# A change to a kernel

A Trainium2 kernel in Tile. Each change is traced through the code before it is run; then its result is given, and at the end why.

## The inputs

From the reference program:

~~~python
D_MODEL = 1024
BATCH = 1
SEQ = 512
DEPTH = 1
HEAD_DIM = 64
N_RWKV_HEADS = 8
RWKV_WIDTH = N_RWKV_HEADS * HEAD_DIM
DECAY_LORA = 64
AAA_LORA = 64
GATE_LORA = 128
GN_EPS = 64e-5
N_Q_HEADS = 8
N_KV_HEADS = 2
Q_PER_KV = N_Q_HEADS // N_KV_HEADS
ATTN_WIDTH = N_Q_HEADS * HEAD_DIM
KV_WIDTH = N_KV_HEADS * HEAD_DIM
WINDOW = 128
BLOCK = 128
RWKV_COLS = 3 * RWKV_WIDTH + DECAY_LORA + AAA_LORA + GATE_LORA
ATTN_COLS = ATTN_WIDTH + 2 * KV_WIDTH
IN_COLS = RWKV_COLS + ATTN_COLS
MIX_WIDTH = RWKV_WIDTH + ATTN_WIDTH
D_FF = 2816
NORM_EPS = 1e-5
kernel_name = 'hymba_rwkv7_swa_sink_macaron'
_first_inputs = setup_inputs
_narrow_inputs = setup_inputs
~~~

The reference program's inputs, by name, type and shape:

~~~text
x: float32 [1, 512, 1024]
norm_ffn1: float32 [1, 1024]
ffn1_gate: float32 [1, 1024, 2816]
ffn1_up: float32 [1, 1024, 2816]
ffn1_down: float32 [1, 2816, 1024]
norm_mix: float32 [1, 1024]
w_in: float32 [1, 1024, 2560]
b_in_attn: float32 [1, 768]
rwkv_shift_mix: float32 [1, 1792]
rwkv_w0: float32 [1, 512]
rwkv_w2: float32 [1, 64, 512]
rwkv_a0: float32 [1, 512]
rwkv_a2: float32 [1, 64, 512]
rwkv_g2: float32 [1, 128, 512]
rwkv_k_k: float32 [1, 512]
rwkv_k_a: float32 [1, 512]
rwkv_r_k: float32 [1, 8, 64]
rwkv_ln_w: float32 [1, 512]
rwkv_ln_b: float32 [1, 512]
attn_sinks: float32 [1, 8]
w_out: float32 [1, 1024, 1024]
norm_ffn2: float32 [1, 1024]
ffn2_gate: float32 [1, 1024, 2816]
ffn2_up: float32 [1, 1024, 2816]
ffn2_down: float32 [1, 2816, 1024]
norm_final: float32 [1024]
~~~

## The kernel

This version passes the check below. Parts that the changes do not touch are left out, as marked.

~~~python
import math
from contextlib import ExitStack
import concourse.bass as bass
import concourse.tile as tile
from concourse import mybir
F32 = mybir.dt.float32
F32R = mybir.dt.float32r
AF = mybir.ActivationFunctionType
ALU = mybir.AluOpType
AX = mybir.AxisListType
P = 128
S = 512
D = 1024
ND = D // P
F = 2816
NF = F // P
C = 64
NC = S // C
# ... lines 19 to 23 left out
LATE = ("wa", "gl", "k0", "r0", "k1")
PE, ACT, DVE = mybir.EngineType.PE, mybir.EngineType.Activation, mybir.EngineType.DVE
POOL, SP = mybir.EngineType.Pool, mybir.EngineType.SP
# ... lines 27 to 36 stand in the diff
         (("pre", 4), "normalize", "norm_mix", (6, 7)),
         (("side", 2), "lora", 0), (("side", 3), "lora", 1), (("side", 4), "lora", 2), (("side", 5), "lora", 3),
         (("side", 13), "bk_nat", 0), (("side", 14), "bk_nat", 1), (("side", 15), "bk_nat", 2), (("side", 16), "bk_nat", 3),
         (("post", 10), "prep_bonus", 0), (("post", 13), "prep_bonus", 1), (("post", 14), "prep_bonus", 2), (("post", 15), "prep_bonus", 3)]
OUTW = 4
MAN1 = {PE, POOL, SP}
STEPS = dict(z="chain_z", zd="evac_z", u="chain_u", uv="evac_uv", ud="evac_ud", s="chain_s", n="state", o="chain_o", oe="evac_o",
             v="values", ve="evac_v", b="below", sc="scores", m="scores_max", w="weigh", we="weigh_end", wa="weigh_act", wd="weigh_dve",
             t="turn", te="evac_t", a="apply", ah="att_high", al="att_low", av="attn_values", vn="evac_vn", bp="bonus", bo="bonus_out",
# ... lines 46 to 51 left out
w.3.0 n.1.1 z.2 w.3.1 gb.2 b.3 te.2 sc.4 we.3 wd.3.1 g.0 zd.2 m.4.0 wa.3.0 u.2 m.4.1 ge.0 t.3 ah.1 uv.2 w.4.0 sc.6 al.1
gb.0 ud.2 s.2 w.4.1 m.6.0 o.2 a.2 n.2.0 oe.2 v.3 ah.2 we.4 te.3 n.2.1 z.3 m.6.1 wa.4.0 b.4 ve.3 al.2 sc.5 wd.4.1 zd.3
w.6.0 u.3 m.5.0 a.3 w.6.1 uv.3 t.4 m.5.1 ah.3 ud.3 s.3 we.6 te.4 al.3 o.3 n.3.0 sc.7 w.5.0 n.3.1 z.4 wa.6.0 m.7.0 b.5
w.5.1 wd.6.1 a.4 m.7.1 zd.4 t.6 oe.3 we.5 ah.4 wd.5.1 w.7.0 u.4 al.4 bp.1 uv.4 te.6 g.1 wd.5.0 w.7.1 bo.1 t.5 ud.4
we.7 s.4 wd.7.0 te.5 o.4 wd.7.1 a.6 oe.4 n.4.0 ge.1 a.5 n.4.1 ah.6 q.1 t.7 al.6 ah.5 b.6 wh.0 gb.1 z.5 al.5 te.7 var.1 ux
wl.0 q.0 a.7 zd.5 var.0 u.5 ah.7 wo.1.0 wh.1 al.7 uv.5 ns.1 s.5 ud.5 wl.1 ht.1 o.5 wo.1.1 n.5.0 oe.5 q.2 n.5.1 z.6 mg.1
b.7 wo.3.0 zd.6 var.2 xa.1 u.6 ns.0 wo.3.1 uv.6 ns.2 ud.6 s.6 xa.3 mh.1 o.6 n.6.0 ht.0 oe.6 ht.2 n.6.1 wo.0.0 mg.2 z.7
mg.0 mh.2 wo.0.1 zd.7 ml.2 mh.0 u.7 ml.1 wh.2 wo.2.0 xa.0 ud.7 wl.2 o.7 wo.2.1 oe.7 ml.0 q.3 wo.5.0 var.3 wh.3 xa.2
wl.3 wo.5.1 wo.4.0 xa.5 ns.3 wo.7.0 ht.3 wo.4.1 mg.3 wo.7.1 wh.4 xa.4 mh.3 wl.4 wo.6.0 ml.3 wo.6.1 xa.7 xa.6
"""
# ... lines 62 to 69 stand in the diff
class Ring:
    def __init__(self, pool, name, n, dt, cols=1024):
        self.t = pool.tile([P, n, cols], dt, tag=name, name=name, bufs=1)
        self.n, self.i = n, 0
    def next(self, c=None):
        t = self.t[:, self.i % self.n]
        self.i += 1
        return t.rearrange("p (k c) -> p k c", c=c) if c else t
class Stream:
    def __init__(self, net, tag, wu, wg, wd):
        self.net, self.nc, self.tag = net, net.nc, tag
        self.pieces, self.raw, self.parts, self.his = [], {}, {}, {}
        self.loaded, self.highs, self.lows = 0, 0, 0
        self.rings = {}
        def add(kind, c, m, idx, nk, n, block):
            p = Piece()
            p.kind, p.c, p.m, p.idx, p.nk, p.n, p.block, p.q = kind, c, m, idx, nk, n, block, len(self.pieces)
            self.pieces.append(p)
        rows = lambda w, r0, nk, c0, n: w[0, r0:r0 + nk * P, c0:c0 + n].rearrange("(k p) c -> p k c", p=P)
        for c in range(6):
            n = min(S, F - c * S)
            nk = 1024 // n
            for m in PRODUCTS:
                for idx in range(4 // nk):
# ... lines 94 to 103 stand in the diff
        return self.rings[k]
    def group(self, pc):
# ... lines 106 to 116 stand in the diff
        self.nc.gpsimd.dma_start(self.raw[pc.kind, pc.c, pc.idx, b], pc.block(i, j), accum_op=ALU.add)
    def add_here(self, pc, b, other):
        a, o = (self.raw[pc.kind, pc.c, pc.idx, x] for x in (b, other))
        self.nc.vector.tensor_tensor(a, a, o, ALU.add)
    def loads(self, upto, by=None):
# ... lines 122 to 138 stand in the diff
            self.his[pc.q] = raw, hi
            self.highs += 1
    def low(self, q):
        while self.lows <= min(q, len(self.pieces) - 1):
            pc = self.pieces[self.lows]
            raw, hi = self.his[pc.q]
            lo = self.ring("lo", LO, F32R).next(pc.n)[:, :pc.nk]
            self.nc.vector.tensor_tensor(lo, raw, hi.bitcast(F32), ALU.subtract)
            self.parts[pc.q] = hi, lo
# ... lines 148 to 157 stand in the diff
        self.low(q)
class Net:
    def __init__(self, ctx, tc, I, out):
        self.tc = tc; self.nc = tc.nc; self.I = I; self.out = out
        pool = lambda **k: ctx.enter_context(tc.tile_pool(**k))
        self.cp = pool(name="const", bufs=1)
        self.sm = pool(name="small", bufs=4)
        self.wp = pool(name="weights", bufs=2)
        self.t8 = pool(name="t8", bufs=1)
        self.t4 = pool(name="t4", bufs=T4)
# ... lines 168 to 172 left out
        self.ds, self.D = {}, {}
        self.dram = pool(name="dram", bufs=1, space=bass.MemoryType.DRAM)
        self.ps = pool(name="ps", bufs=4, space=bass.MemoryType.PSUM)
    def tile2(self, name, shape=(P, S), dt=F32):
        return self.t2.tile(list(shape), dt, tag="t2", name=name)
    def long2(self, name, shape=(P, S), dt=F32):
        return self.l2.tile(list(shape), dt, tag="l2", name=name)
    def tile4(self, name, shape=(P, 2, S), dt=F32):
        return self.t4.tile(list(shape), dt, tag="t4", name=name)
    def extra4(self, tag, name, shape=(P, 2, S), dt=F32):
        return self.x4.tile(list(shape), dt, tag=tag, name=name, bufs=3 if tag == "sc" else 2)
    def tile8(self, name, shape=(P, 4, S), dt=F32):
        return self.t8.tile(list(shape), dt, tag="t8", name=name)
    def psum(self, name, shape=(P, S)):
        return self.ps.tile(list(shape), F32, tag="ps", name=name)
    def psum2(self, name, shape=(P, 2, S)):
        return self.ps.tile(list(shape), F32, tag="ps2", name=name, bufs=2)
    def small(self, name, n, kind=""):
        return self.sm.tile([P, n], F32, tag=f"s{n}{kind}", name=name)
# ... lines 192 to 199 left out
    def consts(self):
        nc, I = self.nc, self.I
        cp = self.cp
        self.pack = cp.tile([P, PACK0], F32, name="pack0")
        self.used = 0
        self.ident = self.const(P)
        nc.gpsimd.memset(self.ident, 1.0)
        nc.gpsimd.affine_select(out=self.ident, in_=self.ident, compare_op=ALU.is_equal, fill=0.0, base=0,
                                pattern=[[-1, P]], channel_multiplier=1)
        self.ones = self.const(1)
        nc.gpsimd.memset(self.ones, 1.0)
        self.mhalf = self.const(32)
        nc.gpsimd.memset(self.mhalf, -0.5)
        raw = cp.tile([ND, P], F32, name="gain1_rows")
        nc.scalar.dma_start(raw, I["norm_ffn1"].rearrange("o (n p) -> (o n) p", p=P))
        self.gain1_rows = raw
    def first_gain(self):
        nc = self.nc
        pt = self.tp("gain1_ps", (P, S))
        nc.tensor.transpose(pt[:, :ND], self.gain1_rows, self.ident[:ND, :ND])
        self.gain1 = self.const(ND)
        nc.vector.tensor_copy(self.gain1, pt[:, :ND])
    def vectors(self):
        nc, I, cp = self.nc, self.I, self.cp
        rows = []
        def add(name, n, src, dst=None):
            rows.append((name, n, src, dst))
# ... lines 227 to 239 left out
        self.col = {}
        r = 0
        for name, k, src, dst in rows:
# ... lines 243 to 246 left out
        pt = self.tp("vec_ps", (P, S))
        nc.tensor.transpose(pt[:, :n], raw, self.ident[:n, :n])
        self.vec = self.const(n)
        nc.vector.tensor_copy(self.vec, pt[:, :n])
    def consts_mix(self):
# ... lines 252 to 286 left out
        nc.gpsimd.dma_start(self.sink, I["attn_sinks"].to_broadcast([P, 8]))
    def v(self, name, j):
        c = self.col[name] + j
        return self.vec[:, c:c + 1]
# ... lines 291 to 331 stand in the diff
        nc.vector.memset(z, 0.0)
        a = self.small("warm_a", 1)
        nc.scalar.activation(a, z[:, 0:1], AF.Copy)
        pt = self.psum("warm_ps")
        for i in range(WARM):
            nc.tensor.matmul(pt, z[:, 0:P], z, start=True, stop=True)
    def split_act(self, name, src, gain):
        nc = self.nc
        t = self.tile4("h_" + name, dt=F32R)
        if gain is None:
            nc.scalar.activation(t[:, 0], src, AF.Copy)
            nc.vector.tensor_tensor(t[:, 1], src, t[:, 0].bitcast(F32), ALU.subtract)
        else:
# ... lines 345 to 356 stand in the diff
        self.nms = self.small("nms", 4, "nms")
        nc.vector.tensor_scalar(self.nms, self.ms, -1.0, None, ALU.mult)
    def stats_spread(self):
        nc = self.nc
        pb = self.psum("rstd_ps")
        for t in range(4):
            nc.tensor.transpose(pb[:, t * P:(t + 1) * P], self.ms[:, t:t + 1].to_broadcast([P, P]), self.ident)
        self.rstd = self.tile2("rstd")
        nc.scalar.activation(self.rstd, pb, AF.Copy)
# ... lines 366 to 370 left out
    def want_high(self, i):
        name, srcs = self.plan.pop(0)
        raw, n = self.weights_load(name, srcs)
        hi, lo = (self.wp.tile([P, 8, P], F32R, tag="o" + x, name=f"{x}_{name}", bufs=OUTW) for x in ("hi", "lo"))
        self.nc.scalar.activation(hi, raw, AF.Copy)
        self.half = name, raw, hi, lo
    def want_low(self, i):
        name, raw, hi, lo = self.half
# ... lines 379 to 383 left out
    def take(self, name):
        if not self.ready:
            self.want()
        got, w = self.ready.pop(0)
        assert got == name, (got, name)
        return w
    def weights(self, name, srcs):
        raw, n = self.weights_load(name, srcs)
        if name.startswith("be"):
            hi, lo = (self.tile4(f"{c}_{name}", (P, 8, P), F32R) for c in ("hi", "lo"))
        else:
            if name[0] == "o":
                hi, lo = (self.wp.tile([P, 8, P], F32R, tag="o" + x, name=f"{x}_{name}", bufs=OUTW) for x in ("hi", "lo"))
            else:
                hi, lo = (self.wsplit.next(P) for x in range(2))
# ... lines 399 to 406 left out
        for dst, src in srcs:
# ... lines 408 to 423 left out
        self.plan = []
        add = lambda name, srcs: self.plan.append((name, srcs))
# ... lines 426 to 434 left out
        for src in range(2):
# ... lines 436 to 440 left out
    def mm3(self, ps, w, k, a, first, last):
        nc = self.nc
        hi, lo = w
        ah, al = a if isinstance(a, list) else (a[:, 0], a[:, 1])
        nc.tensor.matmul(ps, hi[:, k], ah, start=first, stop=False)
        nc.tensor.matmul(ps, hi[:, k], al, start=False, stop=False)
        nc.tensor.matmul(ps, lo[:, k], ah, start=False, stop=last)
    def cols(self, w, c0, n=P):
        return w[0, :, c0:c0 + n].rearrange("(k p) c -> p k c", p=P)
# ... lines 450 to 456 stand in the diff
        return self.ps.tile(list(shape), F32, tag="tp", name=name, bufs=2)
    def operand_turn(self, x, t, h, gain):
        nc = self.nc
        pt = self.tp(f"xt{self.ftag}{t}{h}")
        for j in range(4):
            nc.tensor.transpose(pt[:, j], x[:, h * S + j * P:h * S + (j + 1) * P], self.ident)
        g = gain[:, 4 * h:4 * h + 4].unsqueeze(2).to_broadcast([P, 4, P])
        nc.vector.tensor_tensor(self.xg[t // 2][h][:, :, (t % 2) * P:(t % 2 + 1) * P], pt, g, ALU.mult)
    def operand_sum(self, m, eng=None):
        eng = eng or self.nc.gpsimd
        (a11, a12), (a21, a22) = self.xg
        if m == "M7":
            self.s3 = self.f.tile([P, 4, 256], F32, tag="s3", name=f"s3{self.ftag}", bufs=1)
            eng.tensor_tensor(self.s3, a11, a21, ALU.subtract)
        elif m == "M6":
            eng.tensor_tensor(a21, a22, a21, ALU.subtract)
            eng.tensor_tensor(a11, a11, a21, ALU.add)
        elif m == "M3":
            eng.tensor_tensor(a12, a11, a12, ALU.subtract)
    def operand_split(self, m, t=None):
        (a11, a12), (a21, a22) = self.xg
        src = {"M1": a11, "M7": None, "M2": a12, "M6": a11, "M5": a21, "M3": a12, "M4": a22}[m]
# ... lines 479 to 485 stand in the diff
            src, hi, lo = src[:, :, ts], hi[:, :, ts], lo[:, :, ts]
        self.signed_split(src, hi, lo, m == "M6")
    def signed_split(self, src, hi, lo, negative):
        nc = self.nc
        if negative:
            nc.scalar.activation(hi, src, AF.Copy, scale=-1.0)
            nc.vector.scalar_tensor_tensor(lo, src, -1.0, hi.bitcast(F32), ALU.mult, ALU.subtract)
        else:
            nc.scalar.activation(hi, src, AF.Copy)
            nc.vector.tensor_tensor(lo, src, hi.bitcast(F32), ALU.subtract)
    def acc(self, name):
        return self.ps.tile([P, S], F32, tag="acc", name=name, bufs=6)
    def ffn(self, tag):
        st = self.b if tag == "b" else self.a
        self.due = []
        self.banks = {}
        self.hT = {}
        self.temps = {}
        self.gtr = Ring(self.f, "gt" + tag, 8, F32, S)
        if tag == "a":
            self.xN = self.new_rows()
# ... lines 507 to 513 stand in the diff
            if pc.kind == "gu":
                self.gu_step(st, pc)
            else:
                self.down_step(st, pc)
# ... lines 518 to 523 stand in the diff
            if q == b:
# ... lines 525 to 544 stand in the diff
        hi, lo = self.A[m]
        pieces = [p for p in st.group(pc)]
        both = len(pieces) == 1
        for i in (0, 1) if both else (pc.idx,):
            b = self.bank(f"{tag}{c}", m, i)[:, :pc.n]
            ts = slice(i * P, i * P + P)
            first, last = m in ("M1", "M7", "M2"), m in ("M3", "M4", "M2")
            k = 0
            for p in pieces:
                bh, bl = st.parts[p.q]
# ... lines 555 to 559 left out
    def mm3w(self, ps, ah, al, bh, bl, first, last):
        mm = self.nc.tensor.matmul
        mm(ps, ah, bh, start=first, stop=False, skip_group_check=True)
        mm(ps, al, bh, start=False, stop=False, skip_group_check=True)
        mm(ps, ah, bl, start=False, stop=last, skip_group_check=True)
    def bank(self, unit, m, i):
        b = {"M1": "X", "M6": "X", "M5": "X", "M3": "X", "M7": "Q", "M4": "Q", "M2": "Y"}[m]
        if m in ("M1", "M7", "M2"):
            self.banks[b, i] = self.acc(f"{b}{unit}_{i}")
        return self.banks[b, i]
    def gt(self, name):
        return self.gtr.next()
    def gu_post(self, st, pc, m, c, i):
        nc = self.nc
# ... lines 574 to 580 stand in the diff
        if m == "M2":
            nc.vector.tensor_tensor(T["M1", i], Y, T["M1", i], ALU.add)
        if m == "M5":
            g = T["M5", i]
            nc.vector.tensor_tensor(g, Q, g, ALU.add)
            nc.scalar.activation(g, g, AF.Silu, scale=nms[1])
        if m == "M3":
            g = self.gt(f"sg{u}")[:, :n]
            nc.scalar.activation(g, X, AF.Silu, scale=nms[0])
            h = T.pop(("M1", i))
            nc.vector.scalar_tensor_tensor(h, h, ms[0], g, ALU.mult, ALU.mult)
            self.due.append((pc.q + 2, lambda: self.hidden_turn(st, c, i, h, n)))
        if m == "M4":
            h = T.pop(("M6", i))
            nc.vector.tensor_tensor(h, Q, h, ALU.add)
            nc.vector.scalar_tensor_tensor(h, h, ms[1], T.pop(("M5", i)), ALU.mult, ALU.mult)
            self.due.append((pc.q + 2, lambda: self.hidden_turn(st, c, i + 2, h, n)))
    def hidden_turn(self, st, c, t, h, n):
# ... lines 599 to 704 stand in the diff
            self.nf = self.f.tile([P, D], F32, tag="nf", name="nf", bufs=1)
# ... lines 706 to 716 stand in the diff
            self.z[t] = self.f.tile([P, D], F32, tag="z", name=f"z{t}", bufs=4)
        hs = slice(h * S, h * S + S)
        x, ss = self.xN[t][:, hs], self.fs[t]
        nc.scalar.activation(self.f.tile([P, D], F32, tag="sq", name=f"fsq{t}{h}", bufs=1)[:, :S], x, AF.Square, accum_out=ss[:, h:h + 1])
        nc.vector.tensor_tensor(self.z[t][:, hs], x, self.nf[:, hs], ALU.mult)
    def last_row(self, t, h):
        nc = self.nc
        ss, z = self.fs[t], self.z[t]
        o = ss[:, 2:3]
        nc.vector.tensor_scalar(o, ss[:, 1 - h:2 - h], 1.0 / D, 1e-5, ALU.mult, ALU.add)
        nc.vector.scalar_tensor_tensor(o, ss[:, h:h + 1], 1.0 / D, o, ALU.mult, ALU.add)
        nc.gpsimd.tensor_tensor(o, o, self.mhalf[:, 0:1], ALU.pow)
        for k in range(2):
            zh = z[:, k * S:(k + 1) * S]
            if k == 0:
                nc.vector.tensor_scalar(zh, zh, o, None, ALU.mult)
            else:
# ... lines 734 to 742 stand in the diff
            self.nc.gpsimd.dma_start(self.xd[t], self.xN[t])
    def unspill(self):
        self.xN = self.new_rows()
# ... lines 746 to 752 stand in the diff
        for k in range(ND):
            self.mm3(pt, w, k, (self.xh if name in LATE else self.xn)[k], k == 0, k == ND - 1)
        return pt
    def shift(self, name, m, pt, keep=False):
        nc = self.nc
        if name in LATE:
            p = self.tile2("p_" + name)
# ... lines 760 to 763 left out
        nc.scalar.activation(o, p, AF.Copy, scale=self.omix[:, m:m + 1])
        nc.vector.scalar_tensor_tensor(o[:, 1:], p[:, :S - 1], self.v("mix", m), o[:, 1:], ALU.mult, ALU.add)
        return o
    def attn_in(self, name, pt, bias, o=None):
        nc = self.nc
        if o is None:
            o = self.kept() if "a" in KEEP else self.long2("at_" + name)
        nc.scalar.activation(o, pt, AF.Identity, bias=bias)
        return o
    def normalize(self, gain, ms):
        nc = self.nc
# ... lines 775 to 781 stand in the diff
            pt = self.psum(f"{name}{p}")
            cs = slice(p * P, (p + 1) * P)
            nc.tensor.matmul(pt, w[:, cs], x, start=True, stop=False)
            nc.tensor.matmul(pt, self.low[r, cs], x[r], start=False, stop=True)
            return pt
        pw = product("lw", slice(0, 64), self.w2, self.hw)
        s = self.keep("w", f"rate{p}")
        nc.scalar.activation(s, pw, AF.Sigmoid, bias=self.v("rwkv_w0", p))
        pa = product("la", slice(64, 128), self.a2, self.ha)
# ... lines 791 to 796 left out
        self.w2, self.a2, self.low, self.hw, self.ha = (lw(n) for n in ("w2", "a2", "low", "hw", "ha"))
        for i, (hi, src) in enumerate(((self.w2, I["rwkv_w2"][0]), (self.a2, I["rwkv_a2"][0]))):
# ... lines 799 to 805 left out
        self.L, self.Pd, self.Pi, self.rb, self.kk, self.knb, self.kn, self.rn = {}, {}, {}, {}, {}, {}, {}, {}
# ... lines 807 to 846 left out
    def prep(self, p):
# ... lines 848 to 853 left out
        kk = self.tile2(f"kk{p}")
# ... lines 855 to 860 left out
        nc.scalar.activation(a, a, AF.Identity, scale=self.v("rwkv_k_a", p), bias=self.oka[:, p:p + 1])
# ... lines 862 to 902 left out
        A = self.extra4("su", "Arel", (P, 32, 32))
# ... lines 904 to 939 left out
        py = self.psum("py", (P, 16, 32))
# ... lines 941 to 967 left out
        pt = self.bps[p] = self.psum(f"bonus{p}")
        self.bon[p] = self.rT[p]
        nc.tensor.matmul(pt, self.blk, self.bon[p], start=True, stop=True)
# ... lines 971 to 977 left out
        pt = self.gps[p] = self.psum(f"g_ps{p}")
# ... lines 979 to 984 left out
    def mixer(self):
# ... lines 986 to 1012 left out
        self.xn = []
        names = [n for n, _ in RWKV_TILES] + ["ak", "aq0", "aq1", "aq2", "aq3"]
        sol = None
        pt = None
# ... lines 1017 to 1042 left out
        with self.tc.manual_schedule(engines=MAN):
            w = self.take("in_av")
            pt = self.psum("in_ps_av")
            def part(k0, k1):
                for k in range(k0, k1):
                    self.mm3(pt, w, k, self.xn[k], k == 0, k == ND - 1)
# ... lines 1049 to 1078 left out
        return ap.rearrange("t (p r d) -> t p r d", p=4, r=2)
    def values(self, t):
        pv = self.pv[t] = self.psum(f"pv{t}", (P, 4, P))
# ... lines 1082 to 1088 stand in the diff
        V = self.V[c // 2][(c % 2) * 64:(c % 2) * 64 + 64]
        for i in range(2):
            self.nc.sync.dma_start(SU[64:128, i], V)
    def chain_begin(self):
        nc = self.nc
        self.g2 = self.kept() if "a" in KEEP else self.long2("g2")
# ... lines 1095 to 1098 left out
        self.O, self.SU, self.V, self.bps, self.gps, self.aps, self.ops, self.var, self.y = {}, {}, {}, {}, {}, {}, {}, {}, {}
        self.pz, self.pu, self.pS, self.pv, self.g, self.wo, self.wow = {}, {}, {}, {}, {}, {}, {}
        self.mixed = self.pairs("mx")
# ... lines 1102 to 1141 left out
        pc = self.PC[:, c, 4 * g:4 * g + 4].rearrange("k (p r) -> k p r", r=2).unsqueeze(3).to_broadcast([C, 2, 2, C])
# ... lines 1143 to 1155 left out
    def norm_var(self, t):
        nc = self.nc
        sq, var = self.var[t]
# ... lines 1159 to 1164 left out
    def head_turn(self, t):
        O = self.O.pop(t)
        pt = self.ops[t] = self.psum(f"oT{t}", (P, 4, P))
        for p in range(4):
            self.nc.tensor.transpose(pt[:, p], O[:, p * P:(p + 1) * P], self.ident)
    def mix_gate(self, t):
        nc = self.nc
        pt = self.ops.pop(t)
        ts = slice(t * P, (t + 1) * P)
# ... lines 1174 to 1187 left out
    def split_low(self, pairs, i, t, src):
        hi, lo = (x[:, :, t * P:(t + 1) * P] for x in pairs[i])
# ... lines 1190 to 1238 left out
    def scores_max(self, u, half):
# ... lines 1240 to 1242 left out
        for j in range(2 * half, 2 * half + 2):
            nc.vector.tensor_tensor_reduce(out=sc[:, j, :W], in0=pss[:, j, :W], in1=self.wmask[:, 2 * P - W:], op0=ALU.add,
                                           op1=ALU.max, scale=0.125, scalar=self.sink[:, h * 4 + j:h * 4 + j + 1],
                                           accum_out=m[:, j:j + 1])
# ... lines 1247 to 1273 left out
    def turn(self, u):
        nc = self.nc
        sc, W = self.sc[u][:2]
        pp = self.psum2(f"pT{u}", (P, 2, 4, P))
        for kt in range(W // P):
            for j in range(4):
                nc.tensor.transpose(pp[:, kt, j], sc[:, j, kt * P:(kt + 1) * P], self.ident)
        self.pp[u] = [pp[:, kt] for kt in range(W // P)]
    def evac_t(self, u):
        pp = self.pp.pop(u)
        both = self.t4.tile([P, 2, 4, P], F32, tag="PT", name=f"PT{u}", bufs=3)
# ... lines 1285 to 1287 left out
    def apply(self, u):
# ... lines 1289 to 1292 left out
        PT = self.PT.pop(u)
        k = len(PT)
        for kt in range(k):
            V = self.Vn[:, n + 1 - k + kt, h * 64:h * 64 + 64]
# ... lines 1297 to 1302 left out
    def out_product(self, ps, tiles, w, t, k, first, last):
        ah, al = (x[:, k % 2, t * P:(t + 1) * P] for x in tiles[k // 2])
        bh, bl = (x.rearrange("p (k m) c -> p k (m c)", k=2)[:, k % 2] for x in w)
        self.mm3w(ps, ah, al, bh, bl, first, last)
    def out_att(self, m, half):
# ... lines 1308 to 1310 left out
        for k in (2 * half, 2 * half + 1):
            self.out_product(self.wo[m], self.amix, self.wow[2 * h + half], t, k, k == 0, k == 3)
    def out_add(self, m):
        t, h = m % 4, m // 4
        x = self.xN[t][:, h * S:h * S + S]
        self.nc.vector.tensor_tensor(x, self.wo[m], x, ALU.add)
# ... lines 1317 to 1357 stand in the diff
    with ExitStack() as ctx:
        n = Net(ctx, tc, I, out)
        n.make_plan()
        man = lambda: tc.manual_schedule(engines=MAN_F)
        with tc.manual_schedule(engines=MAN1):
# ... lines 1363 to 1369 stand in the diff
                n.ffn("b")
                n.finish()
_INS = ["x", "norm_ffn1", "ffn1_gate", "ffn1_up", "ffn1_down", "norm_mix", "w_in", "b_in_attn", "rwkv_shift_mix",
        "rwkv_w0", "rwkv_w2", "rwkv_a0", "rwkv_a2", "rwkv_g2", "rwkv_k_k", "rwkv_k_a", "rwkv_r_k", "rwkv_ln_w",
        "rwkv_ln_b", "attn_sinks", "w_out", "norm_ffn2", "ffn2_gate", "ffn2_up", "ffn2_down", "norm_final"]
_OUTS = [((1, S, D), "float32")]
def kernel(**inputs):
# ... lines 1377 to 1388 left out
    for i, (shape, dtype) in enumerate(_OUTS):
        dt = _mybir.dt.from_np(_np.dtype(dtype))
        outs.append(nc.dram_tensor(f"out_{i}_dram", shape, dt, kind="ExternalOutput").ap())
# ... lines 1392 to 1396 left out
~~~

## The check

Each version is built for the chip and then run in the instruction-level simulator with its race detector on. The run must end, and the outputs must be finite and agree with the reference within bounds. A version can fail by a data race, a semaphore race, a deadlock, NaN or inf, wrong values, a read of memory that it has not written, or a refusal by the build. The simulator fills memory that was never written with NaN and refuses most reads of bytes that still belong to an earlier tile. Tile gives a tile its slot at its first write; tiles of one tag take their slots in the order in which the code first writes them, while other ready work may be reordered; a deadlock over slots is found when the kernel is built.

## Change 1, to the kernel above

~~~diff
--- before.py
+++ after.py
@@ -27,10 +27,9 @@
 MAN = {PE, ACT, DVE, POOL, SP}
 AHEAD = 2
 MAN_F = {PE, ACT, DVE, POOL, SP}
-PRODUCTS = ("M1", "M7", "M2", "M6", "M5", "M3", "M4")
-LOADS, LOADS_D, HIGH, LOW, HI, LO = 9, 5, 3, 2, 5, 4
-SUMS_AHEAD = 5
-OPERANDS = {"M2": (0, 0), "M6": (1, 2), "M5": (4, 4), "M3": (5, 6), "M4": (8, 8)}
+PRODUCTS = ("M1", "M2", "M7", "M6", "M5", "M3", "M4")
+LOADS, LOADS_D, HIGH, LOW, HI, LO = 9, 7, 3, 2, 5, 4
+OPERANDS = {"M6": (4, 5), "M5": (6, 6), "M3": (6, 7), "M4": (9, 9)}
 SUMS, NORMS, GRAM = (4, 6, 7, 9), (5, 7, 8, 10), (7, 9, 10, 12)
 BUDGET = (3, 3, 3, 3, 3, 3, 9)
 EXTRA = [(("post", 2), "normalize", "norm_mix", (0, 1, 2)), (("post", 3), "normalize", "norm_mix", (3, 4, 5)),
@@ -62,8 +61,8 @@
 RWKV_TILES = [("wa", 12), ("gl", 13), ("k0", 4), ("r0", 0), ("k1", 5), ("r1", 1), ("k2", 6), ("r2", 2), ("k3", 7), ("r3", 3),
               ("v0", 8), ("v1", 9), ("v2", 10), ("v3", 11)]
 HALVES = (slice(0, 64), slice(64, 128))
-KEEP = "rgvaVO"
-PACK0, PACK, HELD = 1024, 1792 + 768, 512 * sum({"r": 4, "v": 4, "g": 1, "e": 1, "O": 4, "V": 1, "w": 8, "k": 4, "a": 3}[x] for x in KEEP)
+KEEP = "rgvaVOe"
+PACK0, PACK, HELD = 2048, 1792 + 768, 512 * sum({"r": 4, "v": 4, "g": 1, "e": 1, "O": 4, "V": 1, "w": 8, "k": 4, "a": 3}[x] for x in KEEP)
 DECAY = math.exp(-0.5)
 class Piece:
     pass
@@ -94,10 +93,9 @@
                     add("gu", c, m, idx, nk, n, lambda i, j, c=c, n=n, nk=nk, idx=idx:
                         rows((wu, wg)[j], i * S + idx * nk * P, nk, c * S, n))
         self.first_down = len(self.pieces)
-        for m in PRODUCTS:
-            for c in range(6):
-                nk = 2 if c < 5 else 1
-                add("d", c, m, c, nk, S, lambda i, j, c=c, nk=nk: rows(wd, c * S + i * nk * P, nk, j * S, S))
+        for h in range(2):
+            for c in range(NF // 2):
+                add("d", c, None, h, 2, S, lambda i, j, c=c, h=h: rows(wd, c * 256, 2, h * S, S))
     def ring(self, k, n, dt):
         if k not in self.rings:
             self.rings[k] = Ring(self.net.f, k + self.tag, n, dt)
@@ -106,11 +104,7 @@
         return [p for p in self.pieces if (p.kind, p.c, p.m) == (pc.kind, pc.c, pc.m)]
     def tile(self, pc, b):
         n = self.net
-        if pc.kind == "gu":
-            t = self.ring("rawa", 6, F32).next(pc.n) if b[0] == "1" else self.ring("rawb", 4, F32).next(pc.n)
-        else:
-            tag = "rawd" if b[0] == "1" else "raws"
-            t = n.f.tile([P, 2, S], F32, tag=tag, name=f"r{b}{self.tag}{pc.q}", bufs=12 if b[0] == "1" else 5)
+        t = (self.ring("rawa", 6, F32) if b[0] in "1d" else self.ring("rawb", 4, F32)).next(pc.n)
         t = self.raw[pc.kind, pc.c, pc.idx, b] = t[:, :pc.nk]
         return t
     def add(self, pc, b, i, j):
@@ -122,17 +116,22 @@
         while self.loaded < min(upto, len(self.pieces)):
             pc = self.pieces[self.loaded]
             self.loaded += 1
-            b = {"M1": "11", "M7": "12", "M2": "21", "M3": "22"}.get(pc.m)
-            if b:
-                eng = self.nc.gpsimd if pc.kind == "d" and pc.m != "M3" else by or self.nc.sync
-                eng.dma_start(self.tile(pc, b), pc.block(int(b[0]) - 1, int(b[1]) - 1))
-            if pc.m == "M7":
+            by = by or self.nc.sync
+            if pc.kind == "d":
+                by.dma_start(self.tile(pc, "d"), pc.block(0, 0))
+                continue
+            early = pc.c == 0 and pc.m == "M7"
+            for b in {"M1": ["11"], "M7": ["12"] + ["22"] * early, "M2": ["21"], "M3": ["22"] * (pc.c > 0)}.get(pc.m, []):
+                by.dma_start(self.tile(pc, b), pc.block(int(b[0]) - 1, int(b[1]) - 1))
+            if pc.m == "M7" and not early:
                 self.add(pc, "12", 1, 1)
     def high(self, q):
         while self.highs <= min(q, len(self.pieces) - 1):
             self.loads(self.highs + 1)
             pc = self.pieces[self.highs]
-            b = {"M1": "11", "M5": "11", "M2": "21", "M3": "22"}.get(pc.m, "12")
+            b = {"M1": "11", "M5": "11", "M2": "21", "M3": "22", None: "d"}.get(pc.m, "12")
+            if pc.m == "M7" and pc.c == 0:
+                self.add_here(pc, "12", "22")
             raw = self.raw[pc.kind, pc.c, pc.idx, b]
             hi = self.ring("hi", HI, F32R).next(pc.n)[:, :pc.nk]
             self.nc.scalar.activation(hi, raw, AF.Copy)
@@ -148,10 +147,8 @@
             if pc.m == "M7":
                 self.add_here(pc, "12", "11")
                 self.add(pc, "11", 0, 1)
-            elif pc.m == "M6" and pc.kind == "gu":
+            elif pc.m == "M6":
                 self.add_here(pc, "12", "21")
-            elif pc.m == "M6":
-                self.add(pc, "12", 1, 0)
             self.lows += 1
     def split(self, q):
         self.high(q)
@@ -291,41 +288,42 @@
     def start(self, x):
         nc = self.nc
         self.warm()
-        xin = [self.f.tile([P, D], F32, tag="xin", name=f"xin{t}", bufs=4) for t in range(4)]
-        def load(t, h):
-            nc.sync.dma_start(xin[t][:, h * S:h * S + S], x[0, t * P:(t + 1) * P, h * S:h * S + S])
+        self.consts()
+        xin = self.xin = self.new_rows()
+        def load(h, *ts):
+            for t in ts:
+                nc.sync.dma_start(xin[t][:, h * S:h * S + S], x[0, t * P:(t + 1) * P, h * S:h * S + S])
         a = self.a = self.stream("a")
-        load(0, 0)
-        load(1, 0)
+        load(0, 0, 1)
         a.loads(2)
-        load(2, 0)
-        load(3, 0)
+        load(1, 0, 1)
         a.loads(4)
-        load(0, 1)
-        load(1, 1)
+        load(0, 2, 3)
         a.loads(6)
-        load(2, 1)
-        load(3, 1)
-        self.consts()
+        load(1, 2, 3)
         self.first_gain()
-        self.ss = self.small("ss_a", 4, "ss")
+        self.ss = self.small("ss_a", 8, "ss")
         self.operands_begin("a")
-        gain = self.gain1
-        for h in range(2):
-            for t in range(4):
-                self.operand_turn(xin[t], t, h, gain)
-                if h == 0 and t < 2:
-                    self.operand_split("M1", t)
-                if h == 0 and t == 1:
-                    a.split(0)
-                    a.split(1)
-            if h == 0:
-                self.operand_sum("M7")
-                self.operand_split("M7")
-                a.split(2)
-        for t in range(4):
-            self.row_squares(xin[t], t)
-        self.row_scales()
+        for t in range(2):
+            self.operand_turn(xin[t], t, 0, self.gain1)
+            self.operand_split("M1", t)
+        a.split(0)
+        a.split(1)
+    def start_step(self, q):
+        if q in (1, 2, 4):
+            h, ts = {1: (1, (0, 1)), 2: (0, (2, 3)), 4: (1, (2, 3))}[q]
+            for t in ts:
+                self.operand_turn(self.xin[t], t, h, self.gain1)
+        if q == 1:
+            self.operand_split("M2")
+        if q == 2:
+            self.operand_sum("M7")
+        if q == 3:
+            self.operand_split("M7")
+        if q in (4, 5, 6, 7):
+            self.row_squares(self.xin[q - 4], q - 4)
+        if q == 7:
+            self.row_scales()
     def warm(self):
         nc = self.nc
         z = self.tile2("warm", (P, S), mybir.dt.bfloat16)
@@ -345,12 +343,16 @@
             nc.scalar.activation(t[:, 0], src, AF.Copy, scale=gain)
             nc.vector.scalar_tensor_tensor(t[:, 1], src, gain, t[:, 0].bitcast(F32), ALU.mult, ALU.subtract)
         return t
-    def row_squares(self, x, t):
-        self.nc.scalar.activation(self.f.tile([P, D], F32, tag="sq", name=f"sq{t}", bufs=1), x, AF.Square,
-                                  accum_out=self.ss[:, t:t + 1])
-    def row_scales(self):
-        nc = self.nc
-        ss = self.ss
+    def row_squares(self, x, t, h=None):
+        hs = slice(0, D) if h is None else slice(h * S, h * S + S)
+        c = t if h is None else 4 * h + t
+        self.nc.scalar.activation(self.f.tile([P, D], F32, tag="sq", name=f"sq{t}{h}", bufs=1)[:, hs], x[:, hs], AF.Square,
+                                  accum_out=self.ss[:, c:c + 1])
+    def row_scales(self, halves=False):
+        nc = self.nc
+        ss = self.ss[:, 0:4]
+        if halves:
+            nc.vector.tensor_tensor(ss, ss, self.ss[:, 4:8], ALU.add)
         nc.vector.tensor_scalar(ss, ss, 1.0 / D, 1e-5, ALU.mult, ALU.add)
         self.ms = self.small("ms", 4, "ms")
         nc.gpsimd.tensor_tensor(self.ms, ss, self.mhalf[:, 0:4], ALU.pow)
@@ -450,7 +452,8 @@
     def stream(self, tag):
         return Stream(self, tag, *(self.I[f"ffn{1 + (tag == 'b')}_{w}"] for w in ("up", "gate", "down")))
     def operands_begin(self, tag):
-        self.xg = [[self.f.tile([P, 4, 256], F32, tag="xg", name=f"xg{tag}{r}{h}", bufs=4) for h in range(2)] for r in range(2)]
+        xg = [self.f.tile([P, 2, 4, 256], F32, tag="xg", name=f"xg{tag}{r}", bufs=2) for r in range(2)]
+        self.xg = [[t[:, h] for h in range(2)] for t in xg]
         self.A = {}
         self.ftag = tag
     def tp(self, name, shape=(P, 4, P)):
@@ -479,7 +482,8 @@
         if m == "M7":
             src = self.s3
         if m not in self.A:
-            self.A[m] = [self.f.tile([P, 4, 256], F32R, tag="ga", name=f"A{self.ftag}{m}{c}", bufs=14) for c in "hl"]
+            both = self.f.tile([P, 2, 4, 256], F32R, tag="ga", name=f"A{self.ftag}{m}", bufs=7)
+            self.A[m] = [both[:, c] for c in range(2)]
         hi, lo = self.A[m]
         if t is not None:
             ts = slice(t * P, t * P + P)
@@ -507,7 +511,7 @@
         n = len(st.pieces)
         for q in range(n):
             pc = st.pieces[q]
-            st.loads(min(q + LOADS, max(q + LOADS_D, st.first_down, 2 * q - st.first_down)))
+            st.loads(max(q + LOADS_D, min(q + LOADS, st.first_down)))
             st.high(q + HIGH)
             st.low(q + LOW)
             self.early(tag, st, q)
@@ -518,6 +522,8 @@
             while self.due and self.due[0][0] <= q:
                 self.due.pop(0)[1]()
     def early(self, tag, st, q):
+        if tag == "a" and q < 8:
+            self.start_step(q)
         for m, (a, b) in OPERANDS.items():
             if q == a:
                 self.operand_sum(m)
@@ -525,20 +531,17 @@
                 self.operand_split(m)
         if tag == "a" and q == 20:
             self.vectors()
-        if tag == "a" and q == len(st.pieces) - 8:
+        if tag == "a" and q == len(st.pieces) - 6:
             self.consts_mix()
-        if q == st.first_down + 3:
+        fd = st.first_down
+        if q == fd + 2:
             if tag == "b":
                 self.xN = self.new_rows()
             for t in range(4):
                 self.nc.gpsimd.dma_start(self.xN[t], self.I["x"][0, t * P:(t + 1) * P] if tag == "a" else self.xd2[t])
-        for k in range(st.first_down, len(st.pieces)):
-            if q == max(k - SUMS_AHEAD, st.first_down - 2):
-                self.down_sums(st.pieces[k])
-        k = q + LOW
-        if st.first_down <= k < len(st.pieces) or q == st.first_down - 1:
-            for k in range(st.first_down, k + 1) if q == st.first_down - 1 else (k,):
-                self.down_split(st.pieces[k])
+        for k in {fd - 3: (0,), fd - 1: (1,)}.get(q, (q - fd + 2,) if q >= fd else ()):
+            if k < NF // 2:
+                self.down_split(k)
     def gu_step(self, st, pc):
         nc = self.nc
         m, c, tag = pc.m, pc.c, st.tag
@@ -574,7 +577,7 @@
         n, T = pc.n, self.temps
         X, Q, Y = (self.banks[b, i][:, :n] if (b, i) in self.banks else None for b in "XQY")
         u = f"{st.tag}{c}_{i}"
-        ms, nms = ([s[:, t:t + 1] for t in (i, i + 2)] for s in (self.ms, self.nms))
+        ms, nms = ([s[:, t:t + 1] for t in (i, i + 2)] for s in (self.ms, self.nms)) if m in ("M5", "M3", "M4") else (None, None)
         if m in ("M1", "M6", "M5"):
             T[m, i] = self.gt(f"s{m}{u}")[:, :n]
             nc.scalar.activation(T[m, i], X, AF.Copy)
@@ -599,106 +602,86 @@
         nc = self.nc
         nf = n // P
         if c not in self.hT:
-            self.hT[c] = self.f.tile([P, nf, S], F32, tag=f"hT{nf}", name=f"hT{st.tag}{c}", bufs=5 if nf == 4 else 1)
+            self.hT[c] = self.f.tile([P, 4, S], F32, tag="hT", name=f"hT{st.tag}{c}", bufs=6)[:, :nf]
         pt = self.tp(f"ht{st.tag}{c}_{t}")[:, :nf]
         for f in range(nf):
             nc.tensor.transpose(pt[:, f], h[:, f * P:(f + 1) * P], self.ident)
         nc.scalar.activation(self.hT[c][:, :, t * P:(t + 1) * P], pt, AF.Copy)
-    def down_blocks(self, c):
-        hT = self.hT[c]
-        k = hT.shape[1] // 2
-        return [[hT[:, a * k:a * k + k, r * 256:r * 256 + 256] for a in range(2)] for r in range(2)]
-    def down_sums(self, pc):
-        if pc.m not in ("M7", "M6", "M3"):
-            return
-        eng = self.nc.gpsimd
-        (a11, a12), (a21, a22) = self.down_blocks(pc.c)
-        if pc.m == "M7":
-            self.ds[pc.c] = self.f.tile([P, 2, 256], F32, tag="ds", name=f"ds{pc.q}", bufs=5)[:, :pc.nk]
-            eng.tensor_tensor(self.ds[pc.c], a11, a21, ALU.subtract)
-        elif pc.m == "M6":
-            eng.tensor_tensor(a21, a22, a21, ALU.subtract)
-            eng.tensor_tensor(a11, a11, a21, ALU.add)
-        elif pc.m == "M3":
-            eng.tensor_tensor(a12, a11, a12, ALU.subtract)
-    def down_split(self, pc):
-        (a11, a12), (a21, a22) = self.down_blocks(pc.c)
-        m = pc.m
-        src = self.ds[pc.c] if m == "M7" else {"M1": a11, "M2": a12, "M6": a11, "M5": a21, "M3": a12, "M4": a22}[m]
-        both = self.f.tile([P, 2, 2, 256], F32R, tag="dd", name=f"dd{pc.q}", bufs=5)
-        hi, lo = (both[:, x, :pc.nk] for x in range(2))
-        self.signed_split(src, hi, lo, m == "M6")
-        self.D[pc.q] = hi, lo
+    def down_split(self, k):
+        src = self.hT[k // 2][:, 2 * (k % 2):2 * (k % 2) + 2]
+        both = self.f.tile([P, 2, 2, S], F32R, tag="dd", name=f"dd{self.ftag}{k}", bufs=NF // 2)
+        self.signed_split(src, both[:, 0], both[:, 1], False)
+        self.D[k] = both
     def down_step(self, st, pc):
-        m, c, tag = pc.m, pc.c, st.tag
-        first, last = m in ("M1", "M7", "M2"), m in ("M3", "M4", "M2")
+        c, h, tag = pc.c, pc.idx, st.tag
+        last = c == NF // 2 - 1
         if c == 0:
-            for i in range(2):
-                self.bank(f"{tag}d", m, i) if first else None
-        if c == 4:
-            return
-        todo = [(p, i) for i in range(2) for p in ((st.pieces[pc.q - 1], pc) if c == 5 else (pc,))]
-        for p, i in todo:
-            b = self.bank_of(m, i)
-            hi, lo = self.D[p.q]
-            bh, bl = st.parts[p.q]
-            ts = slice(i * P, i * P + P)
-            for kk in range(p.nk):
-                self.mm3w(b, hi[:, kk, ts], lo[:, kk, ts], bh[:, kk], bl[:, kk], first and p.c == 0 and kk == 0, last and p.c == 5)
-        if c == 5:
-            for i in range(2):
-                self.down_post(m, i)
-        if m == "M4":
+            self.da = [self.acc(f"d{tag}{h}{t}") for t in range(4)]
+        both = self.D[c]
+        bh, bl = st.parts[pc.q]
+        for t in range(4):
+            ts = slice(t * P, t * P + P)
+            for k in range(2):
+                self.mm3w(self.da[t], both[:, 0, k, ts], both[:, 1, k, ts], bh[:, k], bl[:, k], c == 0 and k == 0, last and k == 1)
+            if last:
+                self.down_post(t, h)
+                if h:
+                    (self.last_a if tag == "a" else self.last_b)(t)
+        if h:
             (self.tail_a if tag == "a" else self.tail_b)(c)
-    def bank_of(self, m, i):
-        return self.banks[{"M7": "Q", "M4": "Q", "M2": "Y"}.get(m, "X"), i]
-    def down_post(self, m, i):
-        for t, h, sign in {"M1": [(i, 0, 1)], "M7": [(i + 2, 1, -1)], "M2": [(i, 0, 1)], "M6": [(i + 2, 0, 1)], "M5": [(i + 2, 1, -1)],
-                           "M3": [(i, 1, -1)], "M4": [(i + 2, 0, 1)]}[m]:
-            x = self.xN[t][:, h * S:h * S + S]
-            self.nc.vector.scalar_tensor_tensor(x, self.bank_of(m, i), 0.5 * sign, x, ALU.mult, ALU.add)
-    def turn_rows(self, j, gain):
-        nc = self.nc
-        pt = self.tp(f"xt_m{j}", (P, S))
-        for t in range(4):
-            nc.tensor.transpose(pt[:, t * P:(t + 1) * P], self.xN[t][:, j * P:(j + 1) * P], self.ident)
-        g = self.v(gain, j)
-        h = self.xh[j] = self.tile4(f"h_an{j}", dt=F32R)
-        nc.scalar.activation(h[:, 0], pt, AF.Copy, scale=g)
-        nc.vector.scalar_tensor_tensor(h[:, 1], pt, g, h[:, 0].bitcast(F32), ALU.mult, ALU.subtract)
-        if j % 2 == 0:
-            self.xTp = self.f.tile([P, 2, S], F32, tag="xT", name=f"xT{j}", bufs=4)
-        self.xT[j] = self.xTp[:, j % 2]
-        nc.scalar.activation(self.xT[j], pt, AF.Copy)
+    def down_post(self, t, h):
+        x = self.xN[t][:, h * S:h * S + S]
+        self.nc.vector.scalar_tensor_tensor(x, self.da[t], 0.5, x, ALU.mult, ALU.add)
+    def turn_block(self, t, h):
+        nc = self.nc
+        if (h, 0) not in self.xparts:
+            self.xparts[h, 0] = self.f.tile([P, 4, S], F32, tag="xm", name=f"xm{h}", bufs=2)
+            for c in (1, 2):
+                self.xparts[h, c] = self.f.tile([P, 4, S], F32R, tag="xmp", name=f"xmp{h}{c}", bufs=4)
+            for j in range(4):
+                self.xh[4 * h + j] = [self.xparts[h, c][:, j] for c in (1, 2)]
+                self.xT[4 * h + j] = self.xparts[h, 0][:, j]
+        pt = self.tp(f"xt_m{t}{h}")
+        for j in range(4):
+            nc.tensor.transpose(pt[:, j], self.xN[t][:, h * S + j * P:h * S + j * P + P], self.ident)
+        g = self.vec[:, self.col["norm_mix"] + 4 * h:self.col["norm_mix"] + 4 * h + 4].unsqueeze(2).to_broadcast([P, 4, P])
+        x, hi, lo = (self.xparts[h, c][:, :, t * P:t * P + P] for c in range(3))
+        nc.vector.tensor_tensor(x, pt, g, ALU.mult)
+        nc.scalar.activation(hi, x, AF.Copy)
+        nc.vector.tensor_tensor(lo, x, hi.bitcast(F32), ALU.subtract)
     def tail_a(self, c):
         if c == 0:
-            self.xh, self.xT = {}, {}
-            self.ss = self.small("ss_m", 4, "ss")
+            self.xh, self.xT, self.xparts = {}, {}, {}
+            self.ss = self.small("ss_m", 8, "ss")
             self.ready, self.ahead = [], AHEAD
-        if c in (1, 2, 3, 5):
-            self.turn_rows({1: 4, 2: 5, 3: 6, 5: 7}[c], "norm_mix")
-        if c in (1, 2):
-            self.row_squares(self.xN[c - 1], c - 1)
+        if 3 <= c <= 6:
+            self.turn_block(c - 3, 0)
+        if 1 <= c <= 4:
+            self.row_squares(self.xN[c - 1], c - 1, 0)
+        if c in (6, 8):
             self.want()
-    def between(self, gain):
+    def last_a(self, t):
+        if t:
+            self.turn_block(t - 1, 1)
+    def between(self):
         self.first_pts = []
         ws = []
         def part(i, ks):
             for k in ks:
-                self.mm3(self.first_pts[i], ws[i], k, self.xh[k], k == 4, k == 3)
+                self.mm3(self.first_pts[i], ws[i], k, self.xh[k], k == 0, k == 7)
         for i in range(2):
             ws.append(self.take("in_" + RWKV_TILES[i][0]))
             self.first_pts.append(self.psum("in_ps_" + RWKV_TILES[i][0]))
-            part(i, range(4, 8))
-        for j in range(4):
-            self.turn_rows(j, gain)
-        for t in (2, 3):
-            self.row_squares(self.xN[t], t)
-        self.row_scales()
-        part(0, range(4))
+            part(i, range(4))
+            if i == 0:
+                self.turn_block(3, 1)
+        for t in range(4):
+            self.row_squares(self.xN[t], t, 1)
+        self.row_scales(True)
+        part(0, range(4, 8))
         self.want()
         self.stats_spread()
-        part(1, range(4))
+        part(1, range(4, 8))
     def tail_b(self, c):
         nc = self.nc
         if c == 0:
@@ -706,11 +689,12 @@
             nc.sync.dma_start(self.nf, self.I["norm_final"].partition_broadcast(P))
             self.z = {}
             self.fs = {t: self.small(f"fs{t}", 4, "fs") for t in range(4)}
-        for t, h, at in ((0, 0, 1), (0, 1, 1), (1, 0, 2), (1, 1, 2), (2, 1, 3), (3, 1, 3)):
-            if c == at:
-                self.last_half(t, h)
-                if t < 2 and h == 1:
-                    self.last_row(t, 1)
+        if 1 <= c <= 4:
+            self.last_half(c - 1, 0)
+    def last_b(self, t):
+        if t:
+            self.last_half(t - 1, 1)
+            self.last_row(t - 1, 1)
     def last_half(self, t, h):
         nc = self.nc
         if t not in self.z:
@@ -734,9 +718,8 @@
                 nc.scalar.activation(zh, zh, AF.Copy, scale=o)
             nc.sync.dma_start(self.out[0, t * P:(t + 1) * P, k * S:(k + 1) * S], zh)
     def finish(self):
-        for t in (2, 3):
-            self.last_half(t, 0)
-            self.last_row(t, 0)
+        self.last_half(3, 1)
+        self.last_row(3, 1)
     def spill(self):
         self.xd = self.dram.tile([4, P, D], F32, name="x_spill")
         for t in range(4):
@@ -746,7 +729,8 @@
         for t in range(4):
             self.nc.gpsimd.dma_start(self.xN[t], self.xd[t])
     def new_rows(self):
-        return [self.f.tile([P, D], F32, tag="xN", name=f"xN{t}", bufs=4) for t in range(4)]
+        pairs = [self.f.tile([P, 2, D], F32, tag="xN", name=f"xN{i}", bufs=2) for i in range(2)]
+        return [pairs[t // 2][:, t % 2] for t in range(4)]
     def proj(self, name):
         w = self.take("in_" + name)
         pt = self.psum("in_ps_" + name)
@@ -775,7 +759,7 @@
         for m in ms:
             xn = self.tile2(f"xnorm{m}")
             nc.vector.tensor_tensor(xn, self.xT[m], self.rstd, ALU.mult)
-            self.xn.append(self.split_act(f"m{m}", xn, self.v(gain, m)))
+            self.xn.append(self.split_act(f"m{m}", xn, None))
     def lora(self, p):
         nc = self.nc
         def product(name, r, w, x):
@@ -1082,7 +1066,9 @@
         for p in range(4):
             self.nc.tensor.matmul(pv[:, p], self.vT[p][:, t * P:(t + 1) * P], self.cent, start=True, stop=True)
     def evac_v(self, t):
-        self.V[t] = self.tile2(f"V{t}")
+        if t % 2 == 0:
+            self.Vp = self.t4.tile([P, 2, S], F32, tag="Vp", name=f"V{t}", bufs=2)
+        self.V[t] = self.Vp[:, t % 2]
         self.nc.scalar.activation(self.V[t], self.pv.pop(t).rearrange("s p d -> s (p d)"), AF.Copy)
     def below(self, c):
         SU = self.SU[c] = self.extra4("su", f"SU{c}")
@@ -1317,41 +1303,42 @@
     def out_mix(self, next_gain):
         st = self.b = self.stream("b")
         self.operands_begin("b")
-        self.ss = self.small("ss_b", 4, "ss")
+        self.ss = self.small("ss_b", 8, "ss")
         self.xd2 = self.dram.tile([4, P, D], F32, name="x2_spill")
         c = self.col[next_gain]
         gain = self.vec[:, c:c + 8]
         def turn(m):
             t, h = m % 4, m // 4
             self.operand_turn(self.xN[t], t, h, gain)
-            if h == 0:
-                if t < 2:
-                    self.operand_split("M1", t)
-                if t == 3:
-                    self.operand_sum("M7", self.nc.vector)
-                    self.operand_split("M7")
-            else:
+            if t < 2:
+                self.operand_split("M2" if h else "M1", t)
+            if h:
                 self.row_squares(self.xN[t], t)
                 self.nc.gpsimd.dma_start(self.xd2[t], self.xN[t])
+            elif t == 3:
+                self.operand_sum("M7", self.nc.vector)
+                self.operand_split("M7")
         w = {}
-        for m in range(8):
+        done = []
+        for n, m in enumerate((0, 1, 4, 5, 2, 3, 6, 7)):
             t, h = m % 4, m // 4
-            if t == 0:
-                for kp in range(2):
-                    w[kp] = self.take(f"o1_{2 * h + kp}")
+            for i in (2 * h, 2 * h + 1):
+                if i not in w:
+                    w[i] = self.take(f"o1_{i}")
             ps = self.wo[m] = self.acc(f"wo1_{m}")
             for k in range(4):
-                self.out_product(ps, self.mixed, w[k // 2], t, k, k == 0, k == 3)
-            if m in (0, 1) and self.plan:
+                self.out_product(ps, self.mixed, w[2 * h + k // 2], t, k, k == 0, k == 3)
+            if n < 2 and self.plan:
                 self.want()
             self.out_add(m)
-            if m < 4:
-                st.loads(2 * m + 2, self.nc.scalar)
-            if m > 0:
-                turn(m - 1)
-            if m >= 5:
-                st.high(m - 5)
-                st.low(m - 5)
+            if n < 3:
+                st.loads(2 * n + 2, self.nc.scalar)
+            if done:
+                turn(done[-1])
+            done.append(m)
+            if n >= 5:
+                st.high(n - 5)
+                st.low(n - 5)
         turn(7)
         self.row_scales()
 def block(tc, I, out):
@@ -1363,7 +1350,7 @@
             with man():
                 n.start(I["x"])
                 n.ffn("a")
-                n.between("norm_mix")
+                n.between()
             n.mixer()
             with man():
                 n.out_mix("norm_ffn2")
~~~

### Trace

1. Hunks in order.
- Constants: `PRODUCTS` puts M2 before M7, `LOADS_D` becomes 7, `OPERANDS` changes, `KEEP` gains `e`, `PACK0` doubles.
- Stream: down pieces become 2 x 11 plain ones. `tile` sends "d" to ring `rawa`. `loads` brings "22" early for c=0. `high` adds "22" into "12" there, and `low` drops the DMA add for down pieces.
- `start`/`start_step`: `xin` uses tag `xN`, and operands are turned during q=1..4.
- `row_squares`/`row_scales`: halves, with 8 columns of `ss`.
- Paired tiles: `xg` 2, `ga` 7, `xN` 2.
- `ffn`/`early`: load limits, splits and x loads.
- `gu_post` reads `ms` only for M5, M3, M4. `hT` has 6 slots.
- Down: `dd` has 11 slots, with four `acc` banks per half. `turn_block` uses `xm`, `xmp`. `between`, `tail_*`, `last_*`, `finish` and `normalize` change.
- `evac_v` uses `Vp`. `out_mix` takes order 0,1,4,5,2,3,6,7.

2. Piece numbers. c=0..4 give 14 pieces each and c=5 (n=256, nk=4) gives 7, at 70..76. `first_down`=77, 22 down pieces, 99 in all.

3. Do operands precede their products? `start` writes a11 and splits M1. q=1 turns a12 and splits M2 (used at q=2). q=2 turns a21 and forms `s3`; q=3 splits M7 (used at 4). q=4 turns a22 through `start_step` before `operand_sum("M6")`, which then changes a21 and a11. M6 is split at 5 and used at 6; M5 at 6, used at 8. M3 is summed at 6, split at 7, used at 10. M4 is split at 9, used at 12. a12 changes only after M2's split. Row squares run at q=4..7, and `row_scales` at 7 precedes the first `ms` read at q=8. Closed.

4. Does ring `rawa` (6 slots) lose live data? c=0 takes slots 0..3, c=1 takes 4,5,0,1, c=2 takes 2,3,4,5. c=1's "12" (piece 18) loads at q=10. Its slot held c=0's "11", last read by `low(8)` at q=6 and `low(9)` at q=7. c=5 takes slots 2 and 3, so piece 77 goes to slot 4 at q=71. Piece 81 takes slot 2 at q=75, after `low(74)` at q=72. Piece 82 takes slot 3 at q=76, after `low(76)` at q=74. In the down phase piece q+6 reuses piece q's slot, whose low was made at q-2. Closed by `st.low(q + LOW)`.

5. Ring `rawb` (4): c=0 holds 21,21,22,22. Piece 16 loads at q=8 into slot 0, after `low(6)` at q=4. Piece 24 reuses slot 2 at q=16, after M3's low at q=8. M3 of c=0 loads nothing, but its key "22" was written by the early M7 load. `add_here(pc,"12","22")` runs after `loads(self.highs + 1)`. Closed.

6. Are the changed weights formed before they are read? M6 needs `add_here(pc,"12","11")` from M7's low. For c<5, M7 at k is followed by M6 at k+2: `high(k+2)` runs at q=k-1, while `low(k)` ran at q=k-2. For c=5, M7 is 72 and M6 is 73. At q=70 `st.high(q + HIGH)` makes `high(73)`, and only then does `st.low(q + LOW)` make `low(72)`. So M6's hi is a rounding of B12+B22 without B11. With the old order M2 lay between, so this is a new fault in order.

7. What does that do to the value? `low(73)` at q=71 computes `lo = raw - hi` after "12" has gained B11. Then hi+lo is still B11+B12+B22, so the mathematical operand is complete. What is lost is accuracy: lo is now full-sized and rounded to F32R, and `mm3w` omits al*bl. The error is of the order of one F32R rounding in M6, for 256 of 2816 hidden columns. The Trainium skill does not give F32R's width or the check's bounds. The two engines' accesses are ordered by Tile, so it is no race. This stays an accuracy risk.

8. Other combinations: `add(pc,"11",0,1)` in `low(72)` at q=70 precedes `high(74)` at q=71. M6's add of "21" at q=71 precedes `high(76)` at q=73. Closed.

9. PSUM in gate/up: X holds M1,M6,M5,M3; Q holds M7,M4; Y holds M2. M7 still precedes M5's read of Q, and M2 adds to `T["M1"]` before M3 uses it. In down, four accumulators per half draw on six slots. Half 1's first two use free slots and the others follow half 0's `down_post`. Each group starts at c=0,k=0 in its own bank and stops at c=10,k=1. Closed.

10. Ring `gt` (8): each full c allocates eight. c=4's M4 turns end at q=71; M6 of c=5 rewrites those slots at q=73. M1 at q=70 rewrites slots turned by q=69. Closed.

11. Down data: `down_split(k)` runs at 74, 76, then k=q-77+2. k=10 comes at q=85, while `hT[5]` is filled after steps 77 and 78. `hT[k//2][:, 2*(k%2):...]` matches `c * 256` rows. All 11 `dd` tiles stay for half 1 and there are 11 slots. x rows arrive at q=79, before the first `down_post` at q=87. The factor 0.5 needs no sign without the Strassen products.

12. Tails: `tail_a(0)` creates `xparts` before `turn_block(0,0)` at c=3. Half-1 blocks 0..2 follow `down_post` of their row, and block 3 comes in `between`. Products 0..3 of weight 0 read only half 0. `mm3` starts at k=0, stops at k=7 and accepts lists. `turn_block` applies the gain to `xT`, so `split_act(..., None)` applies it once. `ss` columns 0..3 and 4..7 are all written before `row_scales(True)`. `last_row(t,1)` reads both statistics.

13. `out_mix`: takes run o1_0,1 at n=0 and o1_2,3 at n=2, four live in `OUTW`=4 slots. M7's sum comes in `turn(3)`, after a11 and a21 are complete. `turn(7)` precedes M6's sum at q=4. Piece 0 is split at n=5, after `loads(6)`. `Vp` has two slots for four values, none reused. Closed.

14. Space per partition in the down set: before, `rawd` 48 + `raws` 20 + `ds` 10 + `dd` 20 + `hT` 44 = 142 KiB; after, `dd` 88 + `hT` 48 = 136 KiB. `xin` (16) goes, `xmp` adds 32, `xT` and `xm` are both 16. `PACK0` adds 4, `KEEP` 2, `Vp` 8. Other pool sizes and lifetimes are left out, so no total can be formed.

15. Legality: `turn_block` gives VectorE a single PSUM input. New GpSimd work touches SBUF only, and the accumulating DMA stays on `nc.gpsimd`, as the Trainium skill's DMA page requires.

16. Weighing: no race, unwritten read or slot cycle was found. The one definite slip is M6 of c=5, where the stale hi is compensated by `lo = raw - hi`, so the loss is limited to a rounding term in a small share of columns. That line makes a pass likelier than wrong values. The riskiest new access is `high(73)`; unseen space totals are the second risk. The forecast is a pass, with wrong values next.

Verdict before the run: it passes the check (chance of passing: 62 in 100).

### Result

The version passed the check.

## Why change 1 passed

A near version read memory that it had not written, or went out of bounds:

~~~text
RuntimeError: Attempt to read data for sbuf tensor xga1_138 (id: 16) accessed memory that's uninitialized
~~~

From that version to this one:

~~~diff
--- before.py
+++ after.py
@@ -523,4 +523,6 @@
                 self.due.pop(0)[1]()
     def early(self, tag, st, q):
+        if tag == "a" and q < 8:
+            self.start_step(q)
         for m, (a, b) in OPERANDS.items():
             if q == a:
@@ -532,6 +534,4 @@
         if tag == "a" and q == len(st.pieces) - 6:
             self.consts_mix()
-        if tag == "a" and q < 8:
-            self.start_step(q)
         fd = st.first_down
         if q == fd + 2:
~~~

The most breakable point is `operand_sum("M6")` at q=4. `OPERANDS` gives M6 `(4, 5)`, and that sum runs `eng.tensor_tensor(a21, a22, a21, ALU.subtract)`. The a22 half of `xg[1]` gets its first bytes in the same step: `start_step(4)` turns rows 2 and 3 with h=1, and `operand_turn` writes `self.xg[t // 2][h]`. This version calls `self.start_step(q)` at the head of `early`, ahead of the `OPERANDS` loop, so the write is traced before the read and Tile makes the GpSimd sum wait for it.

In the near version the same call stood after the loop. Its message names `xga1`, the tile with r=1 that holds a21 and a22. a21 was already written at q=2 in either order, so the uninitialised part is a22, read by the M6 sum. The message does not name the instruction; the code leaves this reader as the likely one.

The deciding rule comes from the code and the message: Tile orders conflicting accesses as the code traces them, and a read traced before its first writer finds memory that its tile has not written. The chip outcome of the near version is not run.

In stream b, `turn(7)` completes a22 before `ffn("b")` starts, so `start_step` is not needed there.

The trace in hindsight. Step 3 decided it: "q=4 turns a22 through `start_step` before `operand_sum("M6")`", the exact order the near version broke. Step 16 nevertheless ranks `high(73)` as the riskiest access.

The piece numbers, ring slots and byte sums recount correctly.

Steps 6 and 7 hold in the passing version: at q=70 `high(73)` runs before `low(72)`, so M6 of c=5 has a stale hi that `lo` compensates. The pass shows that the loss stays within the bounds in the simulator; its size was not measured. It also settles the build space that step 14 left open because of left-out lines. Step 7's rounding estimate rests on an F32R width that is not given.

To carry over. When preparation is interleaved into a step loop and a producer and a consumer fall on the same step number, check which call stands first in the body, and check every block of a shared tile separately, since a written a21 says nothing about a22.
